# Placement of the start-up scratch tiles for the row squares and the modulation rows in the scratch region

A Trainium2 kernel in raw Bass, reviewed for correctness before it was run.

## The reference

~~~python
import jax, jax.numpy as jnp
from jax import lax
import numpy as np
D_MODEL = 1024
BATCH = 1
SEQ = 512
DEPTH = 1
GRID_W = 64
CTX_LEN = 256
D_FF = 2816
MACARON_WEIGHT = 0.5
S5_WIDTH = 512
S5_GROUP = 16
S5_GROUPS = S5_WIDTH // S5_GROUP
S5_STATE = 64
GLA_HEADS = 4
GLA_DK = 64
GLA_DV = 128
GLA_KEY = GLA_HEADS * GLA_DK
GLA_VAL = GLA_HEADS * GLA_DV
GLA_GATE_RANK = 16
GLA_GATE_NORM = 16.0
GLA_CHUNK = 64
N_DIR = 2
N_BRANCH = 2
N_MOD = 9
RMS_EPS = 1e-6
D_IN = S5_WIDTH + 2 * GLA_KEY + 2 * GLA_VAL + N_DIR * GLA_GATE_RANK + N_BRANCH * D_MODEL
kernel_name = 'hybrid_s5_gla_macaron_dit_layer'
f32 = jnp.float32
def rms_norm(x, g):
    xf = x.astype(f32)
    y = xf * lax.rsqrt(jnp.mean(xf * xf, axis=-1, keepdims=True) + RMS_EPS)
    return (y * g.astype(f32)).astype(x.dtype)
def modulate(h, shift, scale):
    return h * (1 + scale) + shift
def swiglu(h, w_gate, w_up, w_down):
    return (jax.nn.silu(h @ w_gate) * (h @ w_up)) @ w_down
def ffn_sublayer(t, shift, scale, gate, norm_g, w_gate, w_up, w_down):
    h = modulate(rms_norm(t, norm_g), shift, scale)
    return t + gate * (MACARON_WEIGHT * swiglu(h, w_gate, w_up, w_down))
def to_col_major(t, rows):
    b, l, ch = t.shape
    return t.reshape(b, rows, GRID_W, ch).swapaxes(1, 2).reshape(b, l, ch)
def from_col_major(t, rows):
    b, l, ch = t.shape
    return t.reshape(b, GRID_W, rows, ch).swapaxes(1, 2).reshape(b, l, ch)
def _linear_recurrence(e1, e2):
    a1, b1 = e1
    a2, b2 = e2
    return a1 * a2, a2 * b1 + b2
def s5_scan(bu, lam_bar, h0):
    bu = bu.at[:, 0].add(lam_bar * h0)
    a = jnp.broadcast_to(lam_bar, bu.shape)
    _, h = lax.associative_scan(_linear_recurrence, (a, bu), axis=1)
    return h
def s5_discretise(lam_re, lam_im, log_dt, b_re, b_im):
    lam = lax.complex(jnp.minimum(lam_re.astype(f32), -1e-4), lam_im.astype(f32))
    dt = jnp.exp(log_dt.astype(f32))[:, None]
    lam_bar = jnp.exp(lam * dt)
    b = lax.complex(b_re.astype(f32), b_im.astype(f32))
    b_bar = ((lam_bar - 1.0) / lam)[..., None] * b
    return lam_bar, b_bar
def s5_branch(u_lat, u_ctx, lam_re, lam_im, log_dt, b_re, b_im, c_re, c_im, d_skip, glu_w, glu_b, need_ctx):
    def grouped(u):
        b, l, _ = u.shape
        return u.astype(f32).reshape(b, l, S5_GROUPS, S5_GROUP)
    def finish(y, u):
        b, l = u.shape[:2]
        y = y.reshape(b, l, S5_WIDTH) + d_skip.astype(f32) * u.astype(f32)
        y = jax.nn.gelu(y)
        y = y * jax.nn.sigmoid(y @ glu_w.astype(f32) + glu_b.astype(f32))
        return y.astype(u.dtype)
    bsz = u_lat.shape[0]
    ul, uc = grouped(u_lat), grouped(u_ctx)
    y_l = jnp.zeros(ul.shape, f32)
    y_c = jnp.zeros(uc.shape, f32)
    for d in range(N_DIR):
        lam_bar, b_bar = s5_discretise(lam_re[d], lam_im[d], log_dt[d], b_re[d], b_im[d])
        c_mat = lax.complex(c_re[d].astype(f32), c_im[d].astype(f32))
        bu_l = jnp.einsum('blgc,gpc->blgp', ul.astype(jnp.complex64), b_bar)
        bu_c = jnp.einsum('blgc,gpc->blgp', uc.astype(jnp.complex64), b_bar)
        if d == 1:
            bu_l, bu_c = jnp.flip(bu_l, 1), jnp.flip(bu_c, 1)
        h_c = s5_scan(bu_c, lam_bar, jnp.zeros((bsz, S5_GROUPS, S5_STATE), jnp.complex64))
        h_l = s5_scan(bu_l, lam_bar, h_c[:, -1])
        r_l = jnp.einsum('blgp,gcp->blgc', h_l, c_mat).real
        y_l = y_l + (jnp.flip(r_l, 1) if d == 1 else r_l)
        if need_ctx:
            r_c = jnp.einsum('blgp,gcp->blgc', h_c, c_mat).real
            y_c = y_c + (jnp.flip(r_c, 1) if d == 1 else r_c)
    return finish(y_l, u_lat), (finish(y_c, u_ctx) if need_ctx else None)
def gla_chunked(q, k, v, g, s0):
    bsz, nh, l, dk = q.shape
    dv = v.shape[-1]
    n = l // GLA_CHUNK
    q, k, g = [t.reshape(bsz, nh, n, GLA_CHUNK, dk) for t in (q, k, g)]
    v = v.reshape(bsz, nh, n, GLA_CHUNK, dv)
    gc = jnp.cumsum(g, axis=3)
    g_ref = gc[:, :, :, GLA_CHUNK // 2:GLA_CHUNK // 2 + 1]
    g_last = gc[:, :, :, -1:]
    scores = jnp.einsum('bhnid,bhnjd->bhnij', q * jnp.exp(gc - g_ref), k * jnp.exp(g_ref - gc))
    upto_i = jnp.tril(jnp.ones((GLA_CHUNK, GLA_CHUNK), dtype=bool))
    scores = jnp.where(upto_i, scores, 0.0)
    o_intra = jnp.einsum('bhnij,bhnje->bhnie', scores, v)
    kv = jnp.einsum('bhnjd,bhnje->bhnde', k * jnp.exp(g_last - gc), v)
    decay = jnp.exp(g_last[:, :, :, 0])
    def step(s, inp):
        dec, kv_n = inp
        return dec[..., None] * s + kv_n, s
    s_final, s_start = lax.scan(step, s0, (jnp.moveaxis(decay, 2, 0), jnp.moveaxis(kv, 2, 0)))
    s_start = jnp.moveaxis(s_start, 0, 2)
    o_inter = jnp.einsum('bhnid,bhnde->bhnie', q * jnp.exp(gc), s_start)
    return (o_intra + o_inter).reshape(bsz, nh, l, dv), s_final
def gla_branch(q_l, k_l, v_l, r_l, glr_l, q_c, k_c, v_c, r_c, glr_c, gate_up, gate_b, norm_g, need_ctx):
    def heads(t, dh):
        b, l, _ = t.shape
        return t.astype(f32).reshape(b, l, GLA_HEADS, dh).transpose(0, 2, 1, 3)
    def log_decay(glr, d):
        z = glr[..., d * GLA_GATE_RANK:(d + 1) * GLA_GATE_RANK] @ gate_up[d] + gate_b[d]
        return heads(jax.nn.log_sigmoid(z.astype(f32)) / GLA_GATE_NORM, GLA_DK)
    def readout(o, r):
        o = o.transpose(0, 2, 1, 3)
        o = o * lax.rsqrt(jnp.mean(o * o, axis=-1, keepdims=True) + RMS_EPS)
        o = o * norm_g.astype(f32).reshape(GLA_HEADS, GLA_DV)
        b, l = o.shape[:2]
        return (o.reshape(b, l, GLA_VAL) * jax.nn.silu(r.astype(f32))).astype(r.dtype)
    scale = GLA_DK ** -0.5
    lat = (heads(q_l, GLA_DK) * scale, heads(k_l, GLA_DK), heads(v_l, GLA_DV))
    cx = (heads(q_c, GLA_DK) * scale, heads(k_c, GLA_DK), heads(v_c, GLA_DV))
    bsz = q_l.shape[0]
    o_l = jnp.zeros(lat[2].shape, f32)
    o_c = jnp.zeros(cx[2].shape, f32)
    for d in range(N_DIR):
        seq_l = lat + (log_decay(glr_l, d),)
        seq_c = cx + (log_decay(glr_c, d),)
        if d == 1:
            seq_l = tuple(jnp.flip(t, 2) for t in seq_l)
            seq_c = tuple(jnp.flip(t, 2) for t in seq_c)
        oc_d, s_ctx = gla_chunked(*seq_c, jnp.zeros((bsz, GLA_HEADS, GLA_DK, GLA_DV), f32))
        ol_d, _ = gla_chunked(*seq_l, s_ctx)
        o_l = o_l + (jnp.flip(ol_d, 2) if d == 1 else ol_d)
        if need_ctx:
            o_c = o_c + (jnp.flip(oc_d, 2) if d == 1 else oc_d)
    return readout(o_l, r_l), (readout(o_c, r_c) if need_ctx else None)
def token_mixing(h_lat, h_ctx, w_in, s5_lambda_re, s5_lambda_im, s5_log_dt, s5_b_re, s5_b_im, s5_c_re, s5_c_im,
                 s5_d, s5_glu_w, s5_glu_b, s5_out, gla_gate_up, gla_gate_b, gla_norm, gla_out, w_o, rows, need_ctx):
    sizes = (S5_WIDTH, GLA_KEY, GLA_KEY, GLA_VAL, GLA_VAL, N_DIR * GLA_GATE_RANK, D_MODEL, D_MODEL)
    points = np.cumsum(sizes)[:-1].tolist()
    u_l, q_l, k_l, v_l, r_l, glr_l, ga_l, gb_l = jnp.split(h_lat @ w_in, points, axis=-1)
    u_c, q_c, k_c, v_c, r_c, glr_c, ga_c, gb_c = jnp.split(h_ctx @ w_in, points, axis=-1)
    ya_l, ya_c = s5_branch(u_l, u_c, s5_lambda_re, s5_lambda_im, s5_log_dt, s5_b_re, s5_b_im,
                           s5_c_re, s5_c_im, s5_d, s5_glu_w, s5_glu_b, need_ctx)
    q_l, k_l, v_l, r_l, glr_l = [to_col_major(t, rows) for t in (q_l, k_l, v_l, r_l, glr_l)]
    yb_l, yb_c = gla_branch(q_l, k_l, v_l, r_l, glr_l, q_c, k_c, v_c, r_c, glr_c,
                            gla_gate_up, gla_gate_b, gla_norm, need_ctx)
    yb_l = from_col_major(yb_l, rows)
    def merge(ya, yb, ga, gb):
        return (jax.nn.sigmoid(ga) * (ya @ s5_out) + jax.nn.sigmoid(gb) * (yb @ gla_out)) @ w_o
    y_ctx = merge(ya_c, yb_c, ga_c, gb_c) if need_ctx else None
    return merge(ya_l, yb_l, ga_l, gb_l), y_ctx
def setup_inputs(seed: int = 0) -> dict:
    key = jax.random.key(seed)
    ks = iter(jax.random.split(key, 40))
    def nrm(shape, scale):
        return jax.random.normal(next(ks), shape, f32) * scale
    L, D, F = DEPTH, D_MODEL, D_FF
    G, P, C = S5_GROUPS, S5_STATE, S5_GROUP
    lam_im = jnp.broadcast_to(jnp.pi * jnp.arange(P, dtype=f32), (L, N_DIR, G, P)) + nrm((L, N_DIR, G, P), 0.01)
    log_dt = jax.random.uniform(next(ks), (L, N_DIR, G), f32, float(np.log(1e-3)), float(np.log(1e-1)))
    return {
        'x': nrm((BATCH, SEQ, D), 1.0),
        'c': nrm((BATCH, D), 1.0),
        'ctx': nrm((BATCH, CTX_LEN, D), 1.0),
        'c_ctx': nrm((D,), 1.0),
        'ada_w': nrm((L, D, N_MOD * D), D ** -0.5),
        'ada_b': nrm((L, N_MOD * D), 0.02),
        'ffn1_norm': 1.0 + nrm((L, D), 0.02),
        'ffn1_w_gate': nrm((L, D, F), D ** -0.5),
        'ffn1_w_up': nrm((L, D, F), D ** -0.5),
        'ffn1_w_down': nrm((L, F, D), F ** -0.5),
        'mix_norm': 1.0 + nrm((L, D), 0.02),
        'w_in': nrm((L, D, D_IN), D ** -0.5),
        's5_lambda_re': -0.5 + nrm((L, N_DIR, G, P), 0.01),
        's5_lambda_im': lam_im,
        's5_log_dt': log_dt,
        's5_b_re': nrm((L, N_DIR, G, P, C), (2 * C) ** -0.5),
        's5_b_im': nrm((L, N_DIR, G, P, C), (2 * C) ** -0.5),
        's5_c_re': nrm((L, N_DIR, G, C, P), (2 * P) ** -0.5),
        's5_c_im': nrm((L, N_DIR, G, C, P), (2 * P) ** -0.5),
        's5_d': nrm((L, S5_WIDTH), 1.0),
        's5_glu_w': nrm((L, S5_WIDTH, S5_WIDTH), S5_WIDTH ** -0.5),
        's5_glu_b': nrm((L, S5_WIDTH), 0.02),
        's5_out': nrm((L, S5_WIDTH, D), S5_WIDTH ** -0.5),
        'gla_gate_up': nrm((L, N_DIR, GLA_GATE_RANK, GLA_KEY), GLA_GATE_RANK ** -0.5),
        'gla_gate_b': nrm((L, N_DIR, GLA_KEY), 0.1),
        'gla_norm': 1.0 + nrm((L, GLA_VAL), 0.02),
        'gla_out': nrm((L, GLA_VAL, D), GLA_VAL ** -0.5),
        'w_o': nrm((L, D, D), D ** -0.5),
        'ffn2_norm': 1.0 + nrm((L, D), 0.02),
        'ffn2_w_gate': nrm((L, D, F), D ** -0.5),
        'ffn2_w_up': nrm((L, D, F), D ** -0.5),
        'ffn2_w_down': nrm((L, F, D), F ** -0.5),
        'final_norm': 1.0 + nrm((D,), 0.02),
    }
def reference(x, c, ctx, c_ctx, ada_w, ada_b, ffn1_norm, ffn1_w_gate, ffn1_w_up, ffn1_w_down, mix_norm, w_in,
              s5_lambda_re, s5_lambda_im, s5_log_dt, s5_b_re, s5_b_im, s5_c_re, s5_c_im, s5_d, s5_glu_w, s5_glu_b,
              s5_out, gla_gate_up, gla_gate_b, gla_norm, gla_out, w_o, ffn2_norm, ffn2_w_gate, ffn2_w_up,
              ffn2_w_down, final_norm):
    rows = x.shape[1] // GRID_W
    for i in range(DEPTH):
        last = i == DEPTH - 1
        ml = jnp.split((jax.nn.silu(c) @ ada_w[i] + ada_b[i])[:, None, :], N_MOD, axis=-1)
        mc = jnp.split((jax.nn.silu(c_ctx) @ ada_w[i] + ada_b[i])[None, None, :], N_MOD, axis=-1)
        x = ffn_sublayer(x, ml[0], ml[1], ml[2], ffn1_norm[i], ffn1_w_gate[i], ffn1_w_up[i], ffn1_w_down[i])
        ctx = ffn_sublayer(ctx, mc[0], mc[1], mc[2], ffn1_norm[i], ffn1_w_gate[i], ffn1_w_up[i], ffn1_w_down[i])
        h_lat = modulate(rms_norm(x, mix_norm[i]), ml[3], ml[4])
        h_ctx = modulate(rms_norm(ctx, mix_norm[i]), mc[3], mc[4])
        y_lat, y_ctx = token_mixing(h_lat, h_ctx, w_in[i], s5_lambda_re[i], s5_lambda_im[i], s5_log_dt[i],
                                    s5_b_re[i], s5_b_im[i], s5_c_re[i], s5_c_im[i], s5_d[i], s5_glu_w[i],
                                    s5_glu_b[i], s5_out[i], gla_gate_up[i], gla_gate_b[i], gla_norm[i],
                                    gla_out[i], w_o[i], rows, not last)
        x = x + ml[5] * y_lat
        x = ffn_sublayer(x, ml[6], ml[7], ml[8], ffn2_norm[i], ffn2_w_gate[i], ffn2_w_up[i], ffn2_w_down[i])
        if not last:
            ctx = ctx + mc[5] * y_ctx
            ctx = ffn_sublayer(ctx, mc[6], mc[7], mc[8], ffn2_norm[i], ffn2_w_gate[i], ffn2_w_up[i], ffn2_w_down[i])
    return rms_norm(x, final_norm)
_drawn_inputs = setup_inputs
def setup_inputs(seed=0):
    import zlib
    import numpy as np
    out = dict(_drawn_inputs(seed))
    spreads = {}
    factors = {'ffn1_norm': 7.55,
     'mix_norm': 5.651,
     's5_lambda_re': 64.0,
     's5_lambda_im': 26.904,
     's5_log_dt': 35.312,
     's5_b_re': 37.24,
     's5_b_im': 37.472,
     's5_c_re': 38.136,
     's5_c_im': 41.208,
     's5_glu_b': 200.0,
     'gla_gate_b': 3.466,
     'gla_norm': 27.009,
     'ffn2_norm': 25.507,
     'final_norm': 19.828,
     's5_glu_w': 2.881}
    for name, (base, spread) in spreads.items():
        noise = np.random.default_rng([zlib.crc32(name.encode()), seed]).standard_normal(out[name].shape)
        drawn = base * np.exp(spread * noise) if base else spread * noise
        out[name] = __import__('jax').numpy.asarray(drawn.astype(out[name].dtype))
    for name, factor in factors.items():
        out[name] = (out[name] * factor).astype(out[name].dtype)
    return out
~~~

## The kernel before

This version failed with a data race:

~~~text
RaceCondition: Single-core race (core 0)
WRITE(squares_134) without proper synchronization with prior op WRITE(vecs_72) that updates vec_in to 16, but this WRITE only waited on vec_in >= 0. The prior op is SDMA packets on HWDGE queue of Activation (qActDynamicHW) engines 0,1,2,3,4,5,6,7,8,9,10,11 (#0 on engine 0).
Prior Instruction I-9916 : ACT DMACopy out=[dt.float32@vecs_72_set:[[128, 72], [1, 128]]] in=[dt.float32@in_ada_b_dram_set:[[128, 72], [1, 128]]] queue=qActDynamicHW mode=Copy oob_is_err=True cce_op=AluOpType.bypass single_packet=False ant_dge_precooked=True  update:S[vec_in]+=16
Current Instruction I-9933 : ACT Activation wait:S[x_here0]>=16 out=[dt.float32@squares_134_set:[[2048, 128], [1, 1024]], dt.float32@root_69_set:[[6, 128], [1, 1]]] in=[dt.float32@x_in_130_set:[[6144, 128], [1, 1024]], 0, 1, 0] func=ActivationFunctionType.Square  update:S[ms_ok]++1
~~~

Parts that the change does not touch are left out, as marked.

~~~python
from contextlib import ExitStack
import math
import numpy as np
import concourse.bass as bass
from concourse import mybir
F32 = mybir.dt.float32
F32R = mybir.dt.float32r
I32 = mybir.dt.int32
ALU = mybir.AluOpType
ACT = mybir.ActivationFunctionType
AX = mybir.AxisListType
P = 128
D = 1024
KD = D // P
FF = 2816
NL, NC = 512, 256
NT = NL + NC
EPS = 1e-6
G, GC, SP5 = 32, 16, 64
W5 = G * GC
NDIR = 2
DG = NDIR * G
CH = 8
NCH = NT // CH
LCH = NL // CH
SUP = 8
HEADS, DK, DV = 4, 64, 128
KEY, VAL = HEADS * DK, HEADS * DV
RANK = 16
LC = 64
GRID_W = 64
ROWS = NL // GRID_W
C_U, C_Q, C_K, C_V, C_R, C_G = 0, 512, 768, 1024, 1536, 2048
C_GA, C_GB = 2080, 3104
SEG = 4
NSEG = FF // P // SEG
TAIL = FF // P - NSEG * SEG
SLOTS = 4
USEG = 2 * SEG + 4
FFN_UNITS = NSEG * USEG + 2 * TAIL + 4
# ... lines 41 to 59 left out
        p = Part(reps, tiles, side, segs, units, jobs)
        parts.append(p)
        segs, units, jobs = segs + reps, units + reps * p.useg, jobs + reps * p.jseg
    return parts, jobs
BATCHES = G // 8
assert BATCHES == NSEG - 1
PARTS1, FFN1_JOBS = _parts([(1, SEG, False), (NSEG - 1, SEG, True), (1, TAIL, False)])
PARTS2, FFN2_JOBS = _parts([(NSEG, SEG, False), (1, TAIL, False)])
ADA_START = 2
ADA_RING0, ADA_RING = 6, 2
ADA_EARLY = 4
ADA_SHIFT_SUMS = 6
ADA_MIX = 7
ADA_BOTH = 5
def ada_vecs(g):
    return 2 if g < ADA_BOTH else 1
def ada_added(g, k):
    return sum(KD * ada_vecs(q) for q in range(ADA_START, g)) + k * ada_vecs(g)
def ada_acc0(g):
    return 1 if g > ADA_MIX else 0
def ada_summed(nth):
    return ADA_START if nth == 0 else None if nth == 1 else ADA_START + nth - 1
UNIT, JOB = {}, {}
def _number(table, parts):
    n = 0
    for name, count in parts:
        table[name] = n
        n += count
    table["end"] = n
_number(UNIT, [("ffn1", FFN_UNITS), ("k", 2), ("q0", 1), ("glr", 1), ("q1", 1), ("v", 4), ("u", 4), ("r", 4),
               ("gb", 8), ("ga", 8), ("mbA", 2), ("glu", 2), ("mbB", 2), ("ma", 4), ("wo", 8), ("ffn2", FFN_UNITS)])
GLA_ORDER = [("ket", 0, 1), ("sc", 0, 1), ("u", 0, 1), ("kv", 0, 2), ("u", 1, 1), ("z", 2, 1),
             ("ket", 1, 1), ("sc", 1, 1), ("u", 2, 1), ("kv", 1, 2), ("u", 3, 1), ("out", 1, 4), ("z", 3, 1),
             ("ket", 2, 1), ("sc", 2, 1), ("u", 4, 1), ("kv", 2, 2), ("u", 5, 1),
             ("ket", 3, 1), ("sc", 3, 1), ("u", 6, 1), ("kv", 3, 2), ("u", 7, 1), ("out", 3, 4)]
GLA_JOBS = sum(count for _, _, count in GLA_ORDER)
_number(JOB, [("vec", 1), ("x", KD), ("lam", 1), ("row1", 1), ("spread", 1), ("row0", 1), ("col1", 1), ("col0", 1), ("skip", 1),
              ("ffn1", FFN1_JOBS), ("norm1", 2), ("k", 2), ("q0", 1), ("glr", 1), ("q1", 1), ("z0", 1), ("z1", 1),
              ("v", 4), ("vt", 6), ("gla", GLA_JOBS), ("chunks", 32), ("gb", 8), ("ga", 8), ("y", 8),
              ("yt", 4), ("mbA", 4), ("glu", 4), ("mbB", 4), ("ma", KD), ("wo", KD), ("ada7", 1), ("norm2", 2), ("ffn2", FFN2_JOBS),
              ("norm3", 1), ("out", 4)])
NADA = 9 * KD
GJ = {("z", 0): JOB["z0"], ("z", 1): JOB["z1"]}
def _gla_jobs():
    n = JOB["gla"]
    for name, p, count in GLA_ORDER:
        GJ[(name, p)] = n
        n += count
    assert n == JOB["chunks"]
_gla_jobs()
def mb_job(t):
    return JOB["mbA" if t < 4 else "mbB"] + t % 4
CHUNK_ORDER = [("ut", 4), ("r", 1), ("ut", 4), ("r", 1), ("xs", 6), ("r", 1), ("xs", 6), ("r", 1), ("ybt", 4), ("xs", 4)]
CHUNK_JOBS = []
for _name, _count in CHUNK_ORDER:
    for _ in range(_count):
        CHUNK_JOBS.append((_name, sum(n == _name for n, _, _ in CHUNK_JOBS), JOB["chunks"] + len(CHUNK_JOBS)))
CJ = {(n, b): j for n, b, j in CHUNK_JOBS}
def last_user(n):
    for name, count, jobs in (("k", 2, JOB["k"]), ("q0", 1, JOB["q0"]), ("glr", 1, JOB["glr"]), ("q1", 1, JOB["q1"]), ("v", 4, JOB["v"]),
                              ("gb", 8, JOB["gb"]), ("ga", 8, JOB["ga"]), ("wo", 8, JOB["wo"])):
        if UNIT[name] <= n < UNIT[name] + count:
            return jobs + n - UNIT[name]
    if UNIT["r"] <= n < UNIT["r"] + 4:
        return CJ["r", n - UNIT["r"]]
    for name, count in (("mbA", 2), ("glu", 2), ("mbB", 2), ("ma", 4)):
        if UNIT[name] <= n < UNIT[name] + count:
            return JOB[name] + 2 * (n - UNIT[name]) + 1
    if UNIT["u"] <= n < UNIT["u"] + 4:
        return GJ["u", CH - 1]
    v = n - (UNIT["k"] - 4)
    if 0 <= v < 4:
        return JOB["norm1"] - KD + 2 * v + 1
    raise ValueError(n)
TWO_PI = 2 * math.pi
PI_1 = 6.28125
PI_2 = float(np.float32(np.round((TWO_PI - PI_1) * 2**20) / 2**20))
PI_3 = float(np.float32(TWO_PI - PI_1 - PI_2))
ROUND = 12582912.0
PI_MAX = 3.1415925
def build(nc, a, out):
    b_scr = nc.dram_tensor("b_scr", [DG, P, P], F32).ap()
    c_scr = nc.dram_tensor("c_scr", [P, DG, 9, GC], F32).ap()
    k_scr = nc.dram_tensor("k_scr", [GC, G, 15, GC], F32).ap()
    x_scr = nc.dram_tensor("x_scr", [P, KD, NL], F32).ap()
    g_scr = nc.dram_tensor("g_scr", [P, 2 * KD, NL], F32).ap()
    base = (nc.sbuf_base + 63) // 64 * 64
    top = [base]
    def place(name, shape, dt, at=None):
        size = int(np.prod(shape[1:])) * 4
        off = top[0] if at is None else at
        t = nc.alloc_sbuf_tensor_at(name, shape, dt, offset=off)
        if at is None:
            top[0] += (size + 63) // 64 * 64
        assert off + size <= nc.sbuf_usable_end, (name, off + size)
        return t
    KB = 1024
    w_raw = place("w_raw", [P, SLOTS, 1024], F32)
    w_hi_at = top[0]
    w_hi = place("w_hi", [P, SLOTS, 1024], F32R)
    w_lo_at = top[0]
    w_lo = place("w_lo", [P, SLOTS, 1024], F32R)
    h_at = top[0]
    h_hi = place("h_hi", [P, KD, NT], F32R)
    h_lo = place("h_lo", [P, KD, NT], F32R)
    x_at = top[0]
    x = place("x", [P, KD, NT], F32)
    ident = place("ident", [P, P], F32)
    ones = place("ones", [P, P], F32)
    vt = place("vt", [P, P], F32)
    mod = place("mod", [P, NADA, 2], F32)
    amul = place("amul", [P, 3, KD, 2], F32)
    cs = place("cs", [P, KD, 2], F32)
    eps = place("eps", [P, 1], F32)
    halfpi = place("halfpi", [P, 1], F32)
    sgn = place("sgn", [P, 1], F32)
    nsgn = place("nsgn", [P, 1], F32)
    lam8 = place("lam8", [P, 2, DG], F32)
    gn_in = place("gn_in", [4, P], F32)
    gn = place("gn", [P, 4], F32)
    dg5 = place("dg5", [GC, G], F32)
    root = place("root", [P, NT // P], F32)
    decay = place("decay", [P, 2, 12], F32)
    oms = place("oms", [P, 16], F32)
    scratch_at = top[0]
    vecs = place("vecs", [P, P], F32, at=scratch_at)
    act_hi = place("act_hi", [P, SEG, NT], F32R)
    act_lo = place("act_lo", [P, SEG, NT], F32R)
    silu = place("silu", [P, 2, NT], F32)
    gu = place("gu", [P, 2, NT], F32)
    ssq = place("ssq", [P, NT], F32)
    rstd_w = place("rstd_w", [P, NT // P, P], F32)
    s5_at = top[0] - 2 * NT * 4
    ada_at = (nc.sbuf_usable_end - 4 * (ADA_RING + 2) * D) // 64 * 64
    ada_w = place("ada_w", [P, ADA_RING, D], F32, at=ada_at)
    ada_acc = place("ada_acc", [P, 2, D], F32, at=ada_at + 4 * ADA_RING * D)
    m = [scratch_at]
    def mix(name, shape, dt=F32):
        size = int(np.prod(shape[1:])) * 4
        t = place(name, shape, dt, at=m[0])
        m[0] += (size + 63) // 64 * 64
        return t
    u_at = m[0]
    u_tok = mix("u_tok", [NCH, G, CH, GC])
    ut_at = m[0]
    ut = mix("ut", [P, G, NCH])
    qt_at = m[0]
    qt = mix("qt", [P, 2, NL])
    kt = mix("kt", [P, 2, NT])
    v_at = m[0]
    v_sb = mix("v_sb", [P, 6, VAL])
    o_sb = mix("o_sb", [P, 4, VAL])
    glr_at = m[0]
    glr = mix("glr", [2 * RANK, NT])
    zmask = mix("zmask", [P, NT])
    tri = mix("tri", [P, 2, P])
    gate_up = mix("gate_up", [2 * RANK, 2, KEY])
    stream_at = m[0]
    stream = mix("stream", [P, 3, 1024])
    lam_t = mix("lam_t", [P, 16, DG])
    assert m[0] <= nc.sbuf_usable_end
    xs_at = x_at
    e1q = place("e1q", [P, NL], F32, at=x_at)
    kz = place("kz", [P, NL], F32, at=x_at + 2 * KB)
    qz = [place("qz0", [P, 2, NL], F32, at=x_at + 4 * KB), place("qz1", [P, 2, NL], F32, at=ut_at + 8 * KB)]
    ke = place("ke", [P, NT], F32, at=x_at + 8 * KB)
    ket = place("ket", [P, 6, P], F32, at=x_at + 11 * KB)
    at_sb = place("at_sb", [P, 2, 2, 4, P], F32, at=x_at + 14 * KB)
    s_cur = place("s_cur", [P, 2, 2, DV], F32, at=x_at + 22 * KB)
    s_st = place("s_st", [P, 2, 8, DV], F32, at=ut_at)
    g_a = [place("g_a0", [P, NT], F32, at=stream_at), place("g_a1", [P, NT], F32, at=stream_at + 12 * KB)]
    g_b = place("g_b", [P, NT], F32, at=stream_at + 3 * KB)
    g_c = place("g_c", [P, NT], F32, at=stream_at + 6 * KB)
    g_d = place("g_d", [P, NT], F32, at=stream_at + 9 * KB)
    v_t = place("v_t", [P, 4, NT], F32, at=u_at)
    gate_buf = place("gate_buf", [P, 2, NL], F32, at=v_at + 8 * KB)
    stream2 = [place(f"stream2_{b}", [P, 3, 4, P], F32, at=o)
               for b, o in enumerate((stream_at, stream_at + 6 * KB, glr_at))]
    lam_s = place("lam_s", [P, 2, SUP, DG], F32, at=glr_at)
    xs = place("xs", [P, NCH, DG], F32, at=xs_at)
    r_sb = place("r_sb", [P, 4, NL], F32, at=qt_at)
    osq = place("osq", [P, 4, VAL], F32, at=v_at)
    hb = place("hb", [P, LCH, G], F32, at=v_at)
    y_tok = place("y_tok", [LCH, CH, W5], F32, at=u_at)
    y32 = place("y32", [P, 4, NL], F32, at=xs_at)
    y_hi = place("y_hi", [P, 4, NL], F32R, at=xs_at + 8 * KB)
    y_lo = place("y_lo", [P, 4, NL], F32R, at=xs_at + 16 * KB)
    ya_hi = place("ya_hi", [P, 4, NL], F32R, at=ut_at)
    ya_lo = place("ya_lo", [P, 4, NL], F32R, at=v_at)
    gate_b = place("gate_b", [P, KD, NL], F32, at=h_at)
    mb = place("mb", [P, KD, NL], F32, at=h_at + 16 * KB)
    yb_hi = place("yb_hi", [P, 4, NL], F32R, at=h_at + 32 * KB)
    yb_lo = place("yb_lo", [P, 4, NL], F32R, at=h_at + 40 * KB)
    gate_a = place("gate_a", [P, KD, NL], F32, at=u_at)
    m_hi = place("m_hi", [P, KD, NL], F32R, at=h_at)
    m_lo = place("m_lo", [P, KD, NL], F32R, at=h_at + 16 * KB)
    x_in = place("x_in", [P, 6, D], F32, at=h_at)
    ada_w0 = place("ada_w0", [P, ADA_RING0, D], F32, at=h_at + 24 * KB)
    ada_hi = place("ada_hi", [P, ADA_EARLY, D], F32, at=w_hi_at)
    ada_lo = place("ada_lo", [P, ADA_EARLY, D], F32, at=w_lo_at)
    squares = place("squares", [P, 2, D], F32, at=scratch_at)
    ada_row = place("ada_row", [2, 2, D], F32, at=scratch_at + 8 * KB)
    def first_tile(g, k):
        if k < ADA_EARLY:
            return (ada_hi, ada_lo)[g][:, k, :]
        if k < KD - 1:
            return ada_w0[:, 2 * (k - ADA_EARLY) + g, :]
        return ada_lo[:, 3 - g, :]
    s5p = [s5_at]
    def prep(name, shape):
        t = place(name, shape, F32, at=s5p[0])
        s5p[0] += (int(np.prod(shape[1:])) * 4 + 63) // 64 * 64
        assert s5p[0] <= ada_at, name
        return t
    bm = prep("bm", [P, NDIR, 8, GC])
    bms = prep("bms", [P, NDIR, 8, GC])
    c_in = prep("c_in", [P, NDIR, 3, SP5])
    bb_t = prep("bb_t", [P, NDIR, 8, GC])
    kf = prep("kf", [GC, 4, 15, GC])
    powers = prep("powers", [P, 2, 9, DG])
    pr, pis = powers[:, 0, :, :], powers[:, 1, :, :]
    pw = prep("pw", [P, 2, 9, 4])
    coef = prep("coef", [P, 2, DG])
    bb = prep("bb", [P, NDIR, 8, GC])
    bbs = prep("bbs", [P, NDIR, 8, GC])
    cm = prep("cm", [P, NDIR, 8, GC])
    cms = prep("cms", [P, NDIR, 8, GC])
    s5t_at = s5p[0]
    bp = prep("bp", [P, 4, CH, GC])
    cp = prep("cp", [P, 2, 4, 9, GC])
    ptmp = prep("ptmp", [P, 4, 9, GC])
    bt_sb = prep("bt_sb", [P, 4, P])
    s5t = place("s5t", [P, 16, DG], F32, at=s5t_at)
    lam_in = place("lam_in", [DG, 2, P], F32, at=s5t_at + 4 * KB)
    out_sb = place("out_sb", [P, 4, D], F32, at=h_at)
    xg = place("xg", [P, KD, NL], F32, at=h_at + 16 * KB)
    ps = nc.alloc_psum_tensor("ps", [P, 8, 512], F32)
    def lat(j):
        return ps[:, 2 * (j % 4), :]
    def ctx_(j):
        return ps[:, 2 * (j % 4) + 1, :]
    def lam_p(c):
        return ps[:, 2 * c + 1, :].rearrange("p (k g) -> p k g", g=DG)
    def scan_part(c, shape):
        return ps[:, 5 + 2 * c, 0:int(np.prod(shape))].rearrange("p (k g) -> p k g", g=DG)
    def both(j, n):
        return ps[:, 2 * (j % 4):2 * (j % 4) + 2, 0:n]
    def ada_cols(j, c0=0):
        return lat(j)[:, c0:c0 + 2 * KD].rearrange("p (t v) -> p t v", v=2)
    def ada_vec(g, v):
        return ada_acc[:, v + ada_acc0(g), :]
    def ada_late(j):
        return ctx_(j)[:, 0:2 * KD].rearrange("p (t v) -> p t v", v=2)
    ADA_COL = 384
    with ExitStack() as es:
        def sem(name):
            return es.enter_context(nc.semaphore(name))
        job_done = sem("job_done")
        slot_read = [sem(f"slot_read{s}") for s in range(4)]
        w_here = [sem(f"w_here{s}") for s in range(4)]
        w_split = sem("w_split")
        hi_made = sem("hi_made")
        ada_here0 = [[sem(f"ada_first{g}_{k}") for k in range(KD)] for g in range(2)]
        ada_here = [sem(f"ada_here{s}") for s in range(ADA_RING)]
        ada_used = sem("ada_used")
        early_ok = sem("early_ok")
        root_spread = sem("root_spread")
        row_ok = sem("row_ok")
        acc_ok = sem("acc_ok")
        consts = sem("consts")
        small_in = sem("small_in")
        vec_in = sem("vec_in")
        s5_in = sem("s5_in")
        s5_own = sem("s5_own")
        s5_in_used = sem("s5_in_used")
        x_here = [sem(f"x_here{t}") for t in range(6)]
        ms_ok = sem("ms_ok")
        root_ok = sem("root_ok")
        silu_c = sem("silu_c")
        cols_ok = sem("cols_ok")
        gu_ok = sem("gu_ok")
        act_hi_ok = sem("act_hi_ok")
        act_lo_ok = sem("act_lo_ok")
        sq_ok = sem("sq_ok")
        ssq_ok = sem("ssq_ok")
        rstd_ok = sem("rstd_ok")
        xn_ok = sem("xn_ok")
        h_hi_ok = sem("h_hi_ok")
        h_ok = sem("h_ok")
        dve_own = sem("dve_own")
        act_own = sem("act_own")
        pool_own = sem("pool_own")
        slot_taken = sem("slot_taken")
        s5_act = sem("s5_act")
        s5_dve = sem("s5_dve")
        bp_ok = sem("bp_ok")
        c_out = [sem("c_out0"), sem("c_out1")]
        b_out = sem("b_out")
        k_ok = sem("k_ok")
        k_out = sem("k_out")
        x_spilled = sem("x_spilled")
        x_back = sem("x_back")
        st_here = [sem(f"st_here{s}") for s in range(3)]
        st_used = sem("st_used")
        scan_step = sem("scan_step")
        scan_done = sem("scan_done")
        states_ok = sem("states_ok")
        yh_ok = sem("yh_ok")
        yl_ok = sem("yl_ok")
        glu_sig = sem("glu_sig")
        ya_ok = sem("ya_ok")
        yah_ok = sem("yah_ok")
        gate_out = [sem("gate_out0"), sem("gate_out1")]
        gate_a_in = [sem(f"gate_a_in{s}") for s in range(KD)]
        gate_a_used = sem("gate_a_used")
        gate_b_in = [sem(f"gate_b_in{s}") for s in range(KD)]
        gla_c = sem("gla_c")
        masks_ok = sem("masks_ok")
        z_a = sem("z_a")
        z_d = sem("z_d")
        e_a = sem("e_a")
        e_d = sem("e_d")
        s_ok = sem("s_ok")
        o_ok = sem("o_ok")
        o_rs = sem("o_rs")
        ybh_ok = sem("ybh_ok")
        yb_ok = sem("yb_ok")
        ybtok_ok = sem("ybtok_ok")
        m32_ok = sem("m32_ok")
        mh_ok = sem("mh_ok")
        m_ok = sem("m_ok")
        xg_ok = sem("xg_ok")
        rows_ok = sem("rows_ok")
        out_low = sem("out_low")
        out_high = sem("out_high")
        out_done = sem("out_done")
        block = es.enter_context(nc.Block())
        def wait_read(eng, j):
            if j >= 4:
                eng.wait_ge(slot_read[j % 4], j // 4)
        def was_read(eng, j):
            eng.wait_ge(slot_read[j % 4], j // 4 + 1)
        def is_done(eng, j):
            eng.wait_ge(job_done, j + 1)
        S5_LINKS = 4 + 12 + 2
        SMALL = 7
        def ada_src(g, k):
            return a["ada_w"][0][P * k:P * k + P, g * D:g * D + D]
        def ada_slot_free(g, k):
            before = KD * g + k - ADA_RING
            return ada_added(before // KD, before % KD + 1)
        @block.sync
        def _(sp):
            def unit(n, src, view):
                s = n % 4 if isinstance(n, int) else None
                sp.wait_ge(w_split, n + 1)
                sp.dma_start(view, src).then_inc(w_here[s], 16)
            def raw(s, k, c):
                return w_raw[:, s, 0:k * c].rearrange("p (k c) -> p k c", k=k)
            def ada_tile(g, k, first=False):
                s = k % ADA_RING
                if not first:
                    sp.wait_ge(acc_ok, ada_slot_free(g, k))
                sp.dma_start(ada_w[:, s, :], ada_src(g, k)).then_inc(ada_here[s], 16)
            for t in range(4):
                sp.dma_start(x_in[:, t, :], a["x"][0, P * t:P * t + P, :]).then_inc(x_here[t], 16)
            for t in range(2):
                sp.dma_start(x_in[:, 4 + t, :], a["ctx"][0, P * t:P * t + P, :]).then_inc(x_here[4 + t], 16)
            for k in range(KD):
                for g in (1, 0):
                    if k == KD - 1:
                        sp.wait_ge(ada_used, 4 - g)
                    sp.dma_start(first_tile(g, k), ada_src(g, k)).then_inc(ada_here0[g][k], 16)
            def s5_batch(i):
                sp.wait_ge(s5_in_used, i + 1)
                gs = bass.ds(i * 8, 8)
                for d in range(NDIR):
                    for q, name in enumerate(("s5_b_re", "s5_b_im")):
                        src = a[name][0, d, gs].rearrange("g p c -> p g c")
                        sp.dma_start(bm[64 * q:64 * q + 64, d, :, :], src).then_inc(s5_in, 16)
                        sp.dma_start(bms[64 - 64 * q:128 - 64 * q, d, :, :], src).then_inc(s5_in, 16)
                    for q, name in enumerate(("s5_c_re", "s5_c_im", "s5_c_re")):
                        sp.dma_start(c_in[:, d, q, :], a[name][0, d, gs].rearrange("g c p -> (g c) p"))\
                            .then_inc(s5_in, 16)
            def ffn(first, pre, parts, with_ada):
                wg, wu, wd = (a[f"{pre}_{w}"][0] for w in ("w_gate", "w_up", "w_down"))
                gu_src = [w.rearrange("(k p) c -> p k c", p=P) for w in (wg, wu)]
                wd_src = wd.rearrange("(k p) c -> p k c", p=P)
                def seg(part, i):
                    tiles = part.tiles
                    u0 = first + part.units
                    n = i * part.useg + u0
                    f0 = part.segs * SEG
                    if part.side:
                        s5_batch(i)
                    for v in range(2 * tiles):
                        s = (u0 + v) % 4
                        sp.wait_ge(w_split, n + (v + 1))
                        sp.dma_start(raw(s, KD, P), gu_src[v % 2][:, :, bass.ds(i * (SEG * P) + (f0 + v // 2) * P, P)])\
                            .then_inc(w_here[s], 16)
                        if with_ada and part.segs + i == 0:
                            ada_tile(ADA_START, v, v < ADA_RING)
# ... lines 462 to 618 left out
        def _(pe):
# ... lines 620 to 681 left out
            for t in range(KD):
                last = transpose(ada_cols(j)[:, t, :], ada_row[:, 1, P * t:P * t + P])
            last.then_inc(job_done, 1)
            j = JOB["col0"]
# ... lines 686 to 692 left out
            for t in range(KD):
                last = transpose(ada_cols(j, 2 * KD)[:, t, :], ada_row[:, 0, P * t:P * t + P])
            last.then_inc(job_done, 2)
            def s5_side(i, v, j):
# ... lines 697 to 1074 left out
        def _(act):
# ... lines 1076 to 1098 left out
            def row_squares(t):
                act.wait_ge(x_here[t], 16)
                act.activation(squares[:, t % 2, :], x_in[:, t, :], ACT.Square, accum_out=root[:, t:t + 1]).then_inc(ms_ok, 1)
            for t in range(3):
                row_squares(t)
# ... lines 1104 to 1114 left out
            for g in (1, 0):
                j = JOB[f"row{g}"]
                is_done(act, j)
                act.activation(ada_row[:, g, :].rearrange("p (b c) -> p b c", b=2), both(j, 512)[0:2], ACT.Copy)\
                    .then_inc(slot_read[j % 4], 1)
                was_read(act, j)
# ... lines 1121 to 1380 left out
        def _(dve):
# ... lines 1382 to 1386 left out
            TT, TS, STT = dve.tensor_tensor, dve.tensor_scalar, dve.scalar_tensor_tensor
# ... lines 1388 to 1891 left out
_INS = ['x', 'c', 'ctx', 'c_ctx', 'ada_w', 'ada_b', 'ffn1_norm', 'ffn1_w_gate', 'ffn1_w_up', 'ffn1_w_down', 'mix_norm',
# ... lines 1893 to 1895 left out
def kernel(**inputs):
# ... lines 1897 to 1902 left out
    for name in _INS:
        v = _np.ascontiguousarray(inputs[name])
        arrays[f"in_{name}_dram"] = v
        args[name] = nc.dram_tensor(f"in_{name}_dram", v.shape, _mybir.dt.from_np(v.dtype), kind="ExternalInput").ap()
    out = nc.dram_tensor("out_0_dram", (1, NL, D), _mybir.dt.float32, kind="ExternalOutput").ap()
# ... lines 1908 to 1911 left out
~~~

## The change

The first RMS norm gets its sums of squares from ScalarE, which squares each row tile of `x_in` and keeps only the accumulator output in `root`. The squared tile goes to a throw-away buffer, `squares`, and the first two modulation rows pass through `ada_row` on their way to the transposes. The change moves both buffers 8 KB up the scratch region, so that neither shares bytes with `vecs`, which a DMA on the Activation queue fills at the same time. Both still lie inside space that the first FFN uses only later.

~~~diff
--- before.py
+++ after.py
@@ -256,10 +256,10 @@
     x_in = place("x_in", [P, 6, D], F32, at=h_at)
     ada_w0 = place("ada_w0", [P, ADA_RING0, D], F32, at=h_at + 24 * KB)
     ada_hi = place("ada_hi", [P, ADA_EARLY, D], F32, at=w_hi_at)
     ada_lo = place("ada_lo", [P, ADA_EARLY, D], F32, at=w_lo_at)
-    squares = place("squares", [P, 2, D], F32, at=scratch_at)
-    ada_row = place("ada_row", [2, 2, D], F32, at=scratch_at + 8 * KB)
+    squares = place("squares", [P, 2, D], F32, at=scratch_at + 8 * KB)
+    ada_row = place("ada_row", [2, 2, D], F32, at=scratch_at + 16 * KB)
     def first_tile(g, k):
         if k < ADA_EARLY:
             return (ada_hi, ada_lo)[g][:, k, :]
         if k < KD - 1:
~~~

## The check

The check is the build for the chip, then a run in the instruction-level simulator with its race detector on. The run must end, and the outputs must be finite and agree with the reference within bounds. The ways it can end:

A. it passes
B. a data race: two accesses to the same memory (SBUF, PSUM or DRAM) that nothing orders, a PSUM bank conflict among them
C. a semaphore race: a wait that different increments can meet, or an increment or clear that is not ordered with a wait and can change what the wait sees
D. deadlock or hang: instructions wait on each other for ever, whether the build finds the cycle, the simulator stops, or the run times out
E. NaN or inf turns up in an output or on the way
F. wrong values: finite, but they differ from the reference by more than the check allows
G. a read of memory that was never written or still holds another tile's data, or an access out of bounds
H. the build refuses the kernel: no space, an operand or instruction that the hardware rules do not allow, or a check of the builder such as low-precision accumulation
I. the chip stops the program with an error

## The review, before the run

**The addresses, in KB from `scratch_at`.**
- `vecs` is [128,128] F32, 512 bytes per partition, at 0 to 0.5.
- `act_hi` is 4·768·4 = 12 KB, at 0 to 12. `act_lo` is at 12 to 24, `silu` at 24 to 30 and `gu` at 30 to 36.
- `ssq` and `rstd_w` are at 36 to 42. `s5_at` is `top[0] - 2 * NT * 4`, which is 36, so the S5 preparation tiles start there.
- New `squares`: [128,2,1024] is 8 KB, at 8 to 16.
- New `ada_row`: 2·1024·4 = 8 KB, at 16 to 24.

**The reported race.** ScalarE wrote `squares` at 0 to 8 while the DMA wrote `vecs` at 0 to 0.5, and ScalarE waited only on `x_here`. At 8 to 16 the two no longer share a byte, so no wait is needed. Closed.

**`squares` against `ada_row`.** 8–16 and 16–24 are disjoint and both are written by ScalarE. Safe.

**New neighbours at start-up.**
- `ada_row` ends exactly where `silu` begins.
- `ada_w` and `ada_acc` sit in the last 16 KB of SBUF.
- `ada_w0` and `x_in` are at `h_at`; `ada_hi` and `ada_lo` are over `w_hi` and `w_lo`.
- The S5 preparation tiles run from 36 to about 65. `zmask`, `tri` and `gate_up` are at 61 to 67.
- None of these touches 8 to 24. Safe.

**Later users of 8–24: `act_hi`, `act_lo`.** `squares` is never read; only its writes matter. The first activation product needs the normalised `h`, which needs `root` from all six tiles. Each square increments `ms_ok`, so every square precedes the first FFN product.

`ada_row` is read by the `col1` and `col0` transposes. Those end in `last.then_inc(job_done, 1)` and `last.then_inc(job_done, 2)`. The FFN matmuls come later on TensorE, and their products wait on a higher `job_done`. `ada_row` overlapped `act_hi` and `act_lo` before the change as well, under the same ordering. Safe.

**Mixing tiles `u_tok` (0–16), `ut` (16–28), `s_st` and `v_t`.** These belong to the phase after the first FFN. Safe.

**`vecs` against `act_hi[0]`.** TensorE reads `vecs` in the `vec` job, the first of all. The same `job_done` chain covers it, and the change does not affect it.

**`squares[:, t % 2, :]`, the write at t=2 over t=0.** There is no wait between them, but both are ScalarE writes, its queue is strict FIFO, and nobody reads the tile. Only a detector that wants a semaphore for write-after-write on one engine would object. This is a residual doubt.

**Shapes.** `both(j, 512)[0:2]` is [2,2,512], matching `ada_row[:, g, :]` split with b=2. The start partition is 0 and offsets are multiples of 4 bytes. The move needs no extra space, because 24 KB is well below the usable end already asserted.

**Semaphores.** No count changes. The k = 7 tiles reuse `ada_lo[:, 2]` and `ada_lo[:, 3]` after `ada_used` reaches 3 and 4. That fits an increment per tile of row 1, whose tiles k = 2 and k = 3 were there.

**PSUM.** `row1` is job 10, `row0` 12, `col1` 13 and `col0` 14, so they use slots 2, 0, 1 and 2. ScalarE's `slot_read` increment on `row1` frees slot 2 for `col0`. Nothing here moved.

**Numerics.** No arithmetic changed.

**Least trusted place.** The earlier run stopped at ScalarE's first square. The start-up after it (`root_spread`, the early modulation tiles over `w_hi`/`w_lo`, the reuse of `x_in` as `h_hi`) therefore has no evidence from that run. Another unordered overlap there is the main risk. The overlaps whose code is visible are ordered.

Chances: A 0.64, B 0.15, C 0.04, D 0.04, E 0.02, F 0.06, G 0.03, H 0.01, I 0.01.

Forecast: A

## The result

The version failed with a data race.

~~~text
RaceCondition: Single-core race (core 0)
WRITE(squares_134) without proper synchronization with prior op WRITE(squares_134) which is Activation instruction #17, but this WRITE is only synchronized with Activation instructions through #0.
Prior Instruction I-9933 : ACT Activation wait:S[x_here0]>=16 out=[dt.float32@squares_134_set:[[2048, 128], [1, 1024]], dt.float32@root_69_set:[[6, 128], [1, 1]]] in=[dt.float32@x_in_130_set:[[6144, 128], [1, 1024]], 0, 1, 0] func=ActivationFunctionType.Square  update:S[ms_ok]++1
Current Instruction I-9937 : ACT Activation wait:S[x_here2]>=16 out=[dt.float32@squares_134_set:[[2048, 128], [1, 1024]], dt.float32@root_69_set+2:[[6, 128], [1, 1]]] in=[dt.float32@x_in_130_set+2048:[[6144, 128], [1, 1024]], 0, 1, 0] func=ActivationFunctionType.Square  update:S[ms_ok]++1
~~~

## The repair

A later version passed the same check. Against the failing version:

~~~diff
--- before.py
+++ after.py
@@ -251,20 +251,20 @@
     yb_hi = place("yb_hi", [P, 4, NL], F32R, at=h_at + 32 * KB)
     yb_lo = place("yb_lo", [P, 4, NL], F32R, at=h_at + 40 * KB)
     gate_a = place("gate_a", [P, KD, NL], F32, at=u_at)
     m_hi = place("m_hi", [P, KD, NL], F32R, at=h_at)
     m_lo = place("m_lo", [P, KD, NL], F32R, at=h_at + 16 * KB)
     x_in = place("x_in", [P, 6, D], F32, at=h_at)
     ada_w0 = place("ada_w0", [P, ADA_RING0, D], F32, at=h_at + 24 * KB)
     ada_hi = place("ada_hi", [P, ADA_EARLY, D], F32, at=w_hi_at)
     ada_lo = place("ada_lo", [P, ADA_EARLY, D], F32, at=w_lo_at)
-    squares = place("squares", [P, 2, D], F32, at=scratch_at + 8 * KB)
-    ada_row = place("ada_row", [2, 2, D], F32, at=scratch_at + 16 * KB)
+    squares = place("squares", [P, 6, D], F32, at=scratch_at + 9 * KB)
+    ada_row = place("ada_row", [2, 2, D], F32, at=scratch_at + KB)
     def first_tile(g, k):
         if k < ADA_EARLY:
             return (ada_hi, ada_lo)[g][:, k, :]
         if k < KD - 1:
             return ada_w0[:, 2 * (k - ADA_EARLY) + g, :]
         return ada_lo[:, 3 - g, :]
     s5p = [s5_at]
     def prep(name, shape):
         t = place(name, shape, F32, at=s5p[0])
@@ -1092,19 +1092,19 @@
                     act.dma_start(lam_in[:, q, SP5 * h:SP5 * h + SP5], a[name][0].rearrange("d g p -> (d g) p"))\
                         .then_inc(small_in, 16)
             act.dma_start(s5t[:, 0, :], a["s5_log_dt"][0].rearrange("d g -> (d g)").partition_broadcast(P))\
                 .then_inc(small_in, 16)
             act.dma_start(gn_in[:, :], a["gla_norm"][0].rearrange("(r p) -> r p", p=P)).then_inc(small_in, 16)
             act.dma_start(dg5[:, :], a["s5_d"][0].rearrange("(g c) -> c g", c=GC),
                           allow_slow_non_contiguous=True).then_inc(small_in, 16)
             def row_squares(t):
                 act.wait_ge(x_here[t], 16)
-                act.activation(squares[:, t % 2, :], x_in[:, t, :], ACT.Square, accum_out=root[:, t:t + 1]).then_inc(ms_ok, 1)
+                act.activation(squares[:, t, :], x_in[:, t, :], ACT.Square, accum_out=root[:, t:t + 1]).then_inc(ms_ok, 1)
             for t in range(3):
                 row_squares(t)
             j = JOB["vec"]
             is_done(act, j)
             act.activation(vt[:, :], lat(j)[:, 0:P], ACT.Copy).then_inc(slot_read[j % 4], 1)
             was_read(act, j)
             for v, row in enumerate((104, 112)):
                 ins = act.activation(cs[:, :, v], vt[:, row:row + 8], ACT.Silu)
             ins.then_inc(silu_c, 1)
~~~

## Which parts matter

Each of these was run through the same check:

- only the part of the repair at lines 260 to 261 (from `squares = place("squares", [P, 2, D], F32, at=scratch_at + 8 * KB)`) of the failing version: failed with a data race, as before
- only the part of the repair at lines 1101 to 1101 (from `act.activation(squares[:, t % 2, :], x_in[:, t, :], ACT.Square, accum_`) of the failing version: was refused by the build ("IndexError: index 2 for dimension 1 is out of range [0, 2) for [128, 2, 1024]. Note bass does not support negative indexing. /   line 1908, in kernel: build(nc, args, out) /   line 1074, in build: @block.scalar")

## Why

The fault is the reuse of a two-slice buffer with no wait that orders the second use after the first. `squares` has the shape `[P, 2, D]`, and the helper writes slice `t % 2`:

`act.activation(squares[:, t % 2, :], x_in[:, t, :], ACT.Square, accum_out=root[:, t:t + 1]).then_inc(ms_ok, 1)`

The loop `for t in range(3):` runs t = 0, 1, 2. Trips 0 and 2 both write slice 0. The message confirms the pair. The prior instruction waits on `x_here0` and writes `root_69_set`. The current one waits on `x_here2`, writes `root_69_set+2` and reads `x_in_130_set+2048`, which is row tile 2 at 1024 elements per tile. Both outputs start at `squares_134_set`.

The only wait in the helper is `act.wait_ge(x_here[t], 16)`. `x_here[2]` is incremented by the load that `sp` issues for tile 2. No wait on ScalarE progress stands in front of that load in the lines shown. Passing the wait therefore says nothing about trip 0. Each square increments `ms_ok`, but the helper never waits on it. So the tool finds the second write "only synchronized with Activation instructions through #0", while trip 0 is #17. Program order on one engine did not count as ordering for this checker here.

The reuse did not come with this change. `t % 2` was already there in the earlier version, which stopped sooner, at trip 0's overlap with `vecs`. Moving `squares` to 8 KB removed that overlap and let the run reach the next race.

The repair gives each row tile its own slice: `squares` becomes `[P, 6, D]` and the index becomes `t`. No two squares then share a byte, so nothing is left to order between them. The two parts work only together. With the placement lines alone the index is still `t % 2`, and the run failed with a data race as before. With the index alone, the build refused index 2 in a dimension of 2.

The moved offsets follow from the larger size. Six slices of 4 KB take 24 KB. Starting at 8 KB they would cover 8 to 32 and run over `ada_row` at 16 to 24. The repair puts `ada_row` at 1 to 9, clear of `vecs` at 0 to 0.5, and `squares` at 9 to 33, below the S5 tiles that start at 36. Whether other offsets would also pass was not run.

The repair removes the conflict itself, since the two writes no longer meet in memory. No line shown reads `squares`; the useful result goes to `root`, one column per tile. The race was over thrown-away data, so the repair satisfies the checker and no wrong value is shown to have been prevented. Code that is left out could hold a reader, but the repair changes only this one use of the buffer.

## On a chip

Probably only the checker objects: in the code shown nothing reads `squares`, and the accumulator outputs go to separate columns of `root`, so either order of the two writes leaves the same results. The PSUM page of the Trainium skill says that ScalarE's queue is strict first-in-first-out, but nothing shown settles whether one write can overtake another there, and no chip run is shown.

## The review in hindsight

The review found the exact pair and then let it pass as "a residual doubt": "There is no wait between them, but both are ScalarE writes, its queue is strict FIFO, and nobody reads the tile." It went on: "Only a detector that wants a semaphore for write-after-write on one engine would object." The check has a race detector, so what that detector accepts was the question to settle, and the forecast of A left it open.

Two things on the page pointed the other way. The earlier race report was itself about two writes, named no reader, and reasoned only in semaphore values. The kernel also makes ScalarE wait on its own work: the Copy into `ada_row` increments `slot_read` and is followed by `was_read(act, j)`. `row_squares` has no such wait although its slices repeat from t = 2.

The "Least trusted place" then named the unseen start-up code, away from the doubt already written down. The address arithmetic for the moved buffers was right, and the reported overlap with `vecs` was indeed closed.

## What to carry to other kernels

When a change fixes one reported race on a buffer, check every other pair of accesses to that buffer too, because each report here names one pair only. For a rotating scratch such as `t % 2`, find the first trip that reuses a slice and the semaphore wait that orders it after the earlier use. This checker accepted neither queue order on one engine nor the absence of a reader. For a buffer that nothing reads, two candidates are a wait on the engine's own increment (not run here) and a slice for each trip (the repair here). A buffer with a reader must also have each rewrite ordered after the reads, and a larger buffer needs every neighbour's byte range recomputed.
